# A change to a kernel

A Trainium2 kernel in raw Bass. Each change is traced through the code before it is run; then its result is given, and at the end why.

## The inputs

From the reference program:

~~~python
D_MODEL = 1024
BATCH = 1
SEQ = 512
DEPTH = 1
DEC_BATCH = 8
DEC_SEQ = 16
PAST_LEN = 256
CHUNK = 64
GDN_HEADS = 4
GDN_DK = 128
GDN_DV = 128
CONV_W = 4
SWA_HEADS = 8
SWA_KV_HEADS = 2
SWA_GROUP = SWA_HEADS // SWA_KV_HEADS
SWA_HD = 64
WINDOW = 128
WIN_CHUNKS = WINDOW // CHUNK
N_MEM = 256
XA_HEADS = 4
XA_HD = 128
D_FF = 4 * D_MODEL
N_BRANCH = 3
BRANCH_W = 512
DN_ALPHA = (2.0 * DEPTH) ** 0.25
DN_BETA = (8.0 * DEPTH) ** -0.25
LN_EPS = 1e-5
NORM_EPS = 1e-6
GDN_QK = GDN_HEADS * GDN_DK
GDN_V = GDN_HEADS * GDN_DV
GDN_CONV_CH = 2 * GDN_QK + GDN_V
SWA_Q = SWA_HEADS * SWA_HD
SWA_KV = SWA_KV_HEADS * SWA_HD
XA_Q = XA_HEADS * XA_HD
IN_SPLITS = (GDN_CONV_CH, GDN_HEADS, GDN_HEADS, GDN_V, SWA_Q, SWA_KV, SWA_KV, XA_Q, N_BRANCH * D_MODEL)
D_IN = sum(IN_SPLITS)
kernel_name = 'hybrid_gdn_swa_memxattn_stream_step'
~~~

The reference program's inputs, by name, type and shape:

~~~text
x_prompt: float32 [1, 512, 1024]
x_sample: float32 [8, 16, 1024]
state_gdn_s: float32 [1, 8, 4, 128, 128]
state_gdn_conv: float32 [1, 8, 3, 1536]
cache_swa_k: float32 [1, 8, 128, 2, 64]
cache_swa_v: float32 [1, 8, 128, 2, 64]
cache_mem_k: float32 [1, 8, 256, 4, 128]
cache_mem_v: float32 [1, 8, 256, 4, 128]
mem_prompt: float32 [1, 256, 1024]
w_in: float32 [1, 1024, 6408]
conv_w: float32 [1, 4, 1536]
a_log: float32 [1, 4]
dt_bias: float32 [1, 4]
gdn_norm_w: float32 [1, 128]
attn_sinks: float32 [1, 8]
w_mem_kv: float32 [1, 1024, 1024]
w_branch: float32 [1, 3, 512, 1024]
w_o: float32 [1, 1024, 1024]
ln1_g: float32 [1, 1024]
ln1_b: float32 [1, 1024]
w_up: float32 [1, 1024, 4096]
w_down: float32 [1, 4096, 1024]
ln2_g: float32 [1, 1024]
ln2_b: float32 [1, 1024]
~~~

## The kernel

This version passes the check below. Parts that the changes do not touch are left out, as marked.

~~~python
from contextlib import ExitStack
import numpy as np
import concourse.bass as bass
from concourse import mybir
F32 = mybir.dt.float32
F32R = mybir.dt.float32r
ALU = mybir.AluOpType
ACT = mybir.ActivationFunctionType
AX = mybir.AxisListType
P = 128
DM = 1024
KT = DM // P
NP = 512
NB = 8
ST = 16
TOK = NP + NB * ST
HALF = TOK // 2
TT = TOK // P
H = 4
PAD = 3
SPAN = ST + PAD
QW = NP + PAD + NB * SPAN
CW = QW - PAD
HT = 14
# ... lines 25 to 38 left out
def shape_constants():
# ... lines 40 to 53 left out
    put("nstrict_s", np.where((j < i) & same, -1.0, 0.0))
# ... lines 55 to 58 left out
    row, key = np.arange(P)[:, None] // 64, np.arange(256)[None, :] // 64
    put("win0", np.where(key <= row, 0.0, NEG))
    put("win", np.where((key <= row + 2) & (key >= row), 0.0, NEG))
    x = np.arange(240)[None, :]
    put("snew", np.where((x >= 112) & (x < 128), 0.0, NEG))
    put("tokblk", np.arange(P)[:, None] // ST == np.arange(NB)[None, :])
    return c
def level_count(stage, level, t):
    if stage in ("y", "off"):
        return (TT - 1) * (level - 4) + t
    return TT * (level - 1) + t if level < 4 else 3 * TT + (TT - 1) * (level - 4) + t
ROUNDS = [("norm", _n) for _n in range(16)] + [("gcol", 0)]
for _t in range(TT):
    ROUNDS += [(_x, _t) for _x in ("qk", "grow", "brow", "ktr", "vtr")] + ([("kk", _t - 1)] if _t else [])
ROUNDS += [("kk", TT - 1)] + [("ntr", _t) for _t in range(TT)]
for _l in range(1, 7):
    for _x in ("p", "pt", "x", "xt") if _l < 4 else ("y", "x", "xt"):
        ROUNDS += [(_x, level_count(_x, _l, _t)) for _t in range(TT if _l < 4 else TT - 1)
                   if (_x, _l) not in (("pt", 3), ("x", 6))]
for _t in range(4):
    ROUNDS += [("ks", _t), ("vn", _t), ("go", _t), ("ds", _t)]
ROUNDS += [("kst", 0), ("ks", 4), ("vn", 4), ("go", 4)] + [("ss", _n) for _n in range(8)]
ROUNDS += [("on", _n) for _n in range(8)]
ROUND = {r: _n for _n, r in enumerate(ROUNDS)}
DN_BANKS = 6
NPRE = 14
NFILL = 26 - NPRE
def fill_plan():
    steps, ends, done = {}, [], 0
    for r, (stage, n) in enumerate(ROUNDS):
        if stage == "norm":
            k = FILL_NORM
        elif stage in FILL_FIRST and n in FILL_FIRST[stage]:
# ... lines 92 to 107 stand in the diff
          o_y, o_ps, o_pconv, o_pk, o_pv, o_pm, o_ss, o_sconv, o_skT, o_svT):
    with ExitStack() as ctx:
        base = -(-nc.sbuf_base // 32) * 32
        def place(name, at, cols, dtype=F32):
            return nc.alloc_sbuf_tensor_at(name, [P, cols], dtype, offset=base + 4 * at)
        CST, SMALL, XSB, ARENA, WORK, RING = 0, 2560, 3680, 8800, 33448, 47784
        semaphores = {}
        def sem(name):
            if name not in semaphores:
                semaphores[name] = ctx.enter_context(nc.semaphore(name))
            return semaphores[name]
        cst = place("cst", CST, NCONST)
# ... lines 120 to 123 left out
        x_sb = place("x_sb", XSB, KT * TOK)
        x3 = x_sb[:, :].rearrange("p (k t) -> p k t", k=KT)
        arena = place("arena", ARENA, HT * TOK + 12 * TOK + 12 * QW)
        h_sb = arena[:, 0:HT * TOK]
        h3 = h_sb.rearrange("p (k t) -> p k t", k=HT)
        Q0 = HT * TOK
        qkv3 = arena[:, Q0:Q0 + 12 * TOK].rearrange("p (k t) -> p k t", k=12)
        P0 = Q0 + 12 * TOK
        pad3 = arena[:, P0:P0 + 12 * QW].rearrange("p (k t) -> p k t", k=12)
        work = place("work", WORK, 4 * 2560 + 4096)
        ring = place("ring", RING, 4 * 1024)
        small = place("small", SMALL, 1120)
        def word_parts(name, high, low, words):
            return tuple(place(f"{name}_{x}", at, words, F32R)[:, :] for x, at in (("high", high), ("low", low)))
# ... lines 138 to 140 left out
        fill_w = ([place("fill_w", RING + 4096, DM)[:, :]]
                  + [work[:, 10240 + DM * i:10240 + DM * (i + 1)] for i in range(3)])
        def tiles(ap):
            return ap.rearrange("p (t h x) -> p t h x", h=H, x=P)
        NT = tiles(arena[:, P0:P0 + 2560])
# ... lines 146 to 159 left out
        sq_o = [work[:, 4352 + TOK * i:4352 + TOK * (i + 1)] for i in range(2)]
        sq = [ring[:, 0:TOK], ring[:, 1024:1024 + TOK]]
        rn = [ring[:, 2048:2048 + TOK], ring[:, 3072:3072 + TOK]]
        d_sb = [heads(ring[:, 0:512]), heads(ring[:, 512:1024])]
        eg_sb = [heads(ring[:, 1024:1536]), heads(ring[:, 1536:2048])]
        KB, DEC = X, XT
        S = heads(ring[:, 3072:3584])
        r_sb = heads(ring[:, 3584:4096])
        vn_sb = d_sb[0]
        kst_sb = d_sb[1]
        vm_sb = [ring[:, 1024:2048].rearrange("p (b x) -> p b x", b=NB),
                 ring[:, 2048:3072].rearrange("p (b x) -> p b x", b=NB)]
        taken = [0]
        def sm(n, **shape):
            a = taken[0]
            taken[0] += n
            assert taken[0] <= 1120
# ... lines 177 to 189 left out
        egs = sm(32, h=H)
# ... lines 191 to 193 left out
        stats, mv, rstd, nmr = (list(x) for x in zip(*[(sm(12), sm(2), sm(1), sm(1)) for _ in range(2)]))
        psum = ctx.enter_context(nc.psum_tensor("psum", [P, 4096], F32))
        ps = [psum[:, 512 * i:512 * i + 512] for i in range(8)]
# ... lines 197 to 206 stand in the diff
        sm_sb = [a.rearrange("p (u s) -> p u s", u=2)
                 for a in (work[:, 3072:3584], work[:, 3584:4096], ring[:, 0:512])]
# ... lines 209 to 215 stand in the diff
                         for x, at in (("high", high), ("low", low)))
# ... lines 217 to 223 stand in the diff
        SLOTS = (WORK + 10240 + 3 * RAWN, WORK + 10240)
        raw = [place(f"raw{i}", at, RAWN)[:, :] for i, at in enumerate(SLOTS)]
        w_high, w_low = ([place(f"w{i}_{x}", at + d, RAWN, F32R)[:, :] for i, at in enumerate(SLOTS)]
                         for x, d in (("high", RAWN), ("low", 2 * RAWN)))
        PIECE, PIECES = 4 * P, 24
        piece_raw = [ring[:, PIECE * i:PIECE * (i + 1)] for i in (6, 1)]
        piece_parts = [word_parts(f"piece{i}", RING + (2 + 2 * i) * PIECE, RING + (3 + 2 * i) * PIECE, PIECE)
                       for i in range(2)]
# ... lines 232 to 239 stand in the diff
        hid = [parts("hid0", WORK, WORK + 5120, KT * TOK), parts("hid1", ARENA + 5120, ARENA + P0, KT * TOK)]
        relu = [arena[:, P0 + 5120 + TOK * i:P0 + 5120 + TOK * (i + 1)] for i in range(2)]
        xn = [work[:, 1024 * i:1024 * (i + 1)] for i in range(2)]
        ln2gb = work[:, 2048:4096]
        xn2 = xn + [work[:, 4096 + 1024 * i:5120 + 1024 * i] for i in range(3)]
        merged_sum = place("merged_sum", ARENA + 12 * TOK, TOK)[:, :]
# ... lines 246 to 254 left out
        def cols(ap3, c, n=TOK):
            return ap3[:, bass.ds(c * n, n)]
# ... lines 257 to 266 left out
        def wtile(w, n):
            return w[bass.ds(n, 1), :, :].rearrange("a p x -> (a p) x")
        @block.sync
        def _(sp):
            def load(dst, src, name):
                sp.dma_start(dst, src).then_inc(sem(name), 16)
            for j in range(4):
                c = slice(2 * j * TOK, 2 * (j + 1) * TOK)
                load(x_sb[:, c], xT[:, c], f"x{j}_in")
                if j < 2:
                    load(ring[:, j * 1024:(j + 1) * 1024], w_h[j], f"wa{j}_in")
            load(wab.rearrange("p k x -> p (k x)"), w_ab, "ab_in")
            for dst, src in ((dtb, dt_b.to_broadcast([P, 4])), (alog, a_log.to_broadcast([P, 4])), (nrm, norm_w),
                             (cw_sb, conv_w), (ln1c, ln1), (sinkb, sinks_row.to_broadcast([P, 8])),
                             (sinkc, sinks), (cs_in, conv_s)):
                load(dst, src, "par_in")
            def first_load(i):
                for s in range(2):
                    sp.wait_ge(sem("wa_high"), 2 * i - 1 + s)
                    sp.wait_ge(sem("wa_low"), 2 * i - 1 + s)
                    load(ring[:, s * 1024:(s + 1) * 1024], wtile(w_h, 2 * i + s), f"wa{s}_in")
            first_load(1)
            load(cst[:, :], consts, "cst_in")
            with sp.Fori(2, NPRE // 2) as i:
                first_load(i)
            def fill_load(f):
# ... lines 293 to 296 left out
                load(fill_w[f % 4], w_h[NPRE + f], f"quarter{f % 4}_in")
            for f in range(4):
                fill_load(f)
            sp.wait_ge(sem("cs_out"), 1)
            sp.dma_start(o_pconv, pad3[:, :, NP:NP + PAD]).then_inc(sem("conv_st"), 16)
            sp.dma_start(o_sconv, cs_out).then_inc(sem("conv_st"), 16)
# ... lines 303 to 308 stand in the diff
                sp.dma_start(out, h3[:, c, NP - P:NP]).then_inc(sem("out_st"), 16)
# ... lines 310 to 315 stand in the diff
                sp.wait_ge(sem("ss_out"), n + 1)
# ... lines 317 to 333 stand in the diff
                else:
                    sp.wait_ge(sem("pv_mm"), UNITS.index(("ms", 0, p - 1)) + 1)
                for e in range(2):
                    load(cm[:, e, 0, :], cmkT[2 * p + e], "cm_in")
# ... lines 338 to 352 stand in the diff
            def stream_in(n, slot, src, first=False):
                if not first:
                    sp.wait_ge(sem("high_out"), n - 1)
                    sp.wait_ge(sem("low_out"), n - 1)
                load(raw[slot][:, 0:src.shape[-1]], src, f"raw{slot}_in")
# ... lines 358 to 370 left out
            for j in range(2):
                load(ln2gb[:, j * DM:(j + 1) * DM], ln2[j:j + 1, :].to_broadcast([P, DM]), "ln2_in")
# ... lines 373 to 376 left out
            sp.wait_ge(sem("out_st"), 16 * 7)
            sp.wait_ge(sem("conv_st"), 32)
        @block.tensor
        def _(pe):
            def product3(b0, ksteps, weights, k0, act, start=True, stop=True):
                halves = [(ps[b0][:, 0:HALF], slice(0, HALF)), (ps[b0 + 1][:, 0:HALF], slice(HALF, TOK))]
                for k in range(ksteps):
                    c = slice((k0 + k) * P, (k0 + k + 1) * P)
                    for n, (weight, part) in enumerate(((0, 0), (0, 1), (1, 0))):
                        for out, half in halves:
                            mm = pe.matmul(out, weights[weight][:, c], act[part][:, k, half],
# ... lines 388 to 409 left out
                for k in range(KT):
                    mm = pe.matmul(ps[7][:, t * 8:t * 8 + 8], x3[:, k, t * P:(t + 1) * P], wab[:, k, :],
                                   start=k == 0, stop=k == KT - 1)
# ... lines 413 to 424 stand in the diff
                                pe.wait_ge(sem("fill_out"), f)
                        w = fill_w[f % 4][:, k * P:(k + 1) * P]
                        pe.matmul(ps[6][:, :], w, x3[:, k, 0:NP], start=k == 0, stop=k == KT - 1)
# ... lines 428 to 434 stand in the diff
                r = ROUND[stage, n]
                if r >= DN_BANKS:
                    old, m = ROUNDS[r - DN_BANKS]
                    pe.wait_ge(sem(f"{old}_out"), m + 1)
                return ps[r % DN_BANKS]
            def per_head(stage, t, lhsT, rhs):
                b = heads(bank(stage, t)[:, :])
                for h in range(H):
                    mm = pe.matmul(b[:, h, :], lhsT(h), rhs(h), start=True, stop=True)
                mm.then_inc(sem(f"{stage}_mm"), 1)
            def per_head_transpose(stage, t, src):
                b = heads(bank(stage, t)[:, :])
                for h in range(H):
                    mm = pe.transpose(b[:, h, :], src(h), ident)
                mm.then_inc(sem(f"{stage}_mm"), 1)
# ... lines 450 to 455 left out
            for n in range(8):
                fill_before("norm", 2 * n)
                pe.wait_ge(sem("sq_out"), n + 1)
                for j, c in enumerate((slice(0, NP), slice(NP, TOK))):
# ... lines 460 to 462 left out
            b = bank("gcol", 0)
# ... lines 464 to 470 left out
            fill_before("qk", 0)
# ... lines 472 to 492 left out
            def update(level, t):
# ... lines 494 to 499 left out
                else:
                    pe.wait_ge(sem("xt_out"), level_count("xt", level - 1, t) + 1)
# ... lines 502 to 505 left out
            for level in (1, 2, 3):
                for t in range(TT):
# ... lines 508 to 510 left out
                    else:
                        pe.wait_ge(sem("p_out"), level_count("p", level - 1, t) + 1)
                        pe.wait_ge(sem("pt_out"), level_count("pt", level - 1, t) + 1)
# ... lines 514 to 531 left out
            def new_values(t):
                fill_before("vn", t)
                pe.wait_ge(sem("r_out"), t + 1)
                per_head("vn", t, lambda h: XT[:, t, h, :], lambda h: r_sb[:, h, :])
            for t in range(TT - 1):
                fill_before("ks", t)
                pe.wait_ge(sem("xt_out"), level_count("xt", 6, t) + 1)
# ... lines 539 to 552 left out
                per_head("ds", t, lambda h: KD[:, t, h, :], lambda h: vn_sb[:, h, :])
            pe.wait_ge(sem("s0_in"), 16)
            b = heads(bank("kst", 0)[:, :])
            for h in range(H):
# ... lines 557 to 562 left out
            per_head_transpose("ks", 4, lambda h: kst_sb[:, h, :])
            pe.wait_ge(sem("xt_out"), level_count("xt", 3, 4) + 1)
# ... lines 565 to 567 left out
            b = heads(bank("go", 4)[:, :])
            pe.wait_ge(sem("vn_out"), 5)
            for h in range(H):
# ... lines 571 to 582 left out
                          start=True, stop=True).then_inc(sem("ss_mm"), 1)
            for n in range(4):
                pe.wait_ge(sem("osq_out"), n + 1)
                for j, c in enumerate((slice(0, NP), slice(NP, TOK))):
# ... lines 587 to 607 stand in the diff
                    mm = pe.transpose(b, mkv[:, st, h * P:(h + 1) * P], ident)
            mm.then_inc(sem("mkT_mm"), 1)
            def scores(n):
# ... lines 611 to 620 left out
                if kind == "ws":
                    for e in range(2):
                        j = 2 * m + e
                        for g in range(2):
                            r = slice(64 * g, 64 * g + 64)
                            q = qs_sb[r, j, :, :].rearrange("p m t -> p (m t)")
                            pe.matmul(b[r, e, 0:P], q, ck_sb[r, j, :], start=True, stop=True)
# ... lines 628 to 633 left out
                if kind == "ms":
                    pe.wait_ge(sem("cm_in"), 64 * (m + 1))
                    for e in range(2):
                        for h in range(H):
# ... lines 638 to 642 left out
            def probs_turned(n):
# ... lines 644 to 647 left out
                for u in range(2):
                    for st in range(2):
                        mm = pe.transpose(b[:, (2 * u + st) * P:(2 * u + st + 1) * P],
                                          sm_sb[n % 3][:, u, st * P:(st + 1) * P], ident)
                mm.then_inc(sem("pT_mm"), 1)
            def values(n):
                kind, t, m = UNITS[n]
                pe.wait_ge(sem("pT_out"), n + 1)
                if n >= 1:
                    pe.wait_ge(sem("at_out"), n)
                b, pT = ps[5], pT_sb[n % 2]
                for u in range(2):
# ... lines 660 to 666 stand in the diff
                            mm = pe.matmul(b[:, u * P:(u + 1) * P], mkv[:, st, c:c + P], pT[:, u, st, :], **go)
                    if kind == "ws":
                        for g in range(2):
# ... lines 670 to 676 stand in the diff
                            for st in range(2):
                                c = 512 * st + h * P
                                mm = pe.matmul(b[:, h * 32 + 16 * u:h * 32 + 16 * u + 16],
                                               cm[:, u, 1, c:c + P],
                                               pT[:, u, st, 32 * h + 16 * u:32 * h + 16 * u + 16],
                                               start=st == 0, stop=st == 1)
# ... lines 683 to 698 left out
            pe.wait_ge(sem("ck_in"), 32)
            pe.wait_ge(sem("qs_out"), 1)
            pe.wait_ge(sem("kv_out"), 4)
# ... lines 702 to 713 left out
                    pe.wait_ge(sem("high_out"), n + 1)
                    pe.wait_ge(sem("low_out"), n + 1)
# ... lines 716 to 718 left out
                        pe.wait_ge(sem("at_out"), NU)
# ... lines 720 to 732 left out
                    pe.wait_ge(sem("high_out"), n + 1)
                    pe.wait_ge(sem("low_out"), n + 1)
# ... lines 735 to 741 left out
            def to_tokens(t, done):
                if t >= 2:
                    pe.wait_ge(sem(f"{done}_norm"), t - 1)
# ... lines 745 to 747 left out
                mm.then_inc(sem(f"{done}_turn"), 1)
# ... lines 749 to 778 left out
        def _(dve):
            steps = [0]
            def then_wait(ins):
                steps[0] += 1
                ins.then_inc(sem("dve_step"), 1)
                dve.wait_ge(sem("dve_step"), steps[0])
# ... lines 785 to 851 left out
            def result(stage, n):
                dve.wait_ge(sem(f"{stage}_mm"), n + 1)
                return ps[ROUND[stage, n] % DN_BANKS]
            then_wait(dve.tensor_copy(gcl.rearrange("p t x -> p (t x)"), result("gcol", 0)[:, 0:40]))
# ... lines 856 to 860 left out
                dve.tensor_tensor(NT[:, t], heads(result("kk", t)[:, :]), DEC[:, t], ALU.mult
                                  ).then_inc(sem("kk_out"), 1)
# ... lines 863 to 870 left out
                dve.tensor_tensor(KB[:, t], qkv3[:, 4:8, t * P:(t + 1) * P], heads(result("brow", t)[:, :]),
                                  ALU.mult).then_inc(sem("brow_out"), 1)
# ... lines 873 to 909 left out
            def residual(t):
                b = heads(result("ks", t)[:, :])
                dve.tensor_tensor(r_sb, b, bc(nbeg[:, t, :], P), ALU.mult).then_inc(sem("ks_out"), 1)
                dve.wait_ge(sem("ks_out"), t + 1)
                dve.tensor_tensor(r_sb, r_sb, VB[:, t], ALU.add).then_inc(sem("r_out"), 1)
            for t in range(TT - 1):
                residual(t)
                b = heads(result("ds", t)[:, :])
# ... lines 918 to 928 left out
            for h in range(H):
# ... lines 930 to 936 left out
            stream_states(H - 1)
            for n in range(4):
                dve.wait_ge(sem("on_out"), 2 * n + 2)
                then_wait(dve.reciprocal(rn_o[n % 2], rn_o[n % 2]))
                then_wait(dve.scalar_tensor_tensor(oG[:, n, :], oG[:, n, :], nrm[:, 0:1], rn_o[n % 2],
                                                   ALU.mult, ALU.mult))
                if n == 0:
                    dve.wait_ge(sem("z_out"), 1)
# ... lines 945 to 956 stand in the diff
                                ).then_inc(sem("kv_out"), 1)
            def low_part(n, slot, width=8 * P):
                dve.wait_ge(sem("high_out"), n + 1)
                dve.tensor_tensor(w_low[slot][:, 0:width], raw[slot][:, 0:width], w_high[slot][:, 0:width],
                                  ALU.subtract).then_inc(sem("low_out"), 1)
# ... lines 962 to 1013 left out
            dve.tensor_tensor(op[2][1], oX, op[2][0], ALU.subtract).then_inc(sem("op_out"), 1)
            low_part(1, 1, RAWN)
            def merge(i, first, width=RAWN):
                total = merged_sum
                for s in range(2):
# ... lines 1019 to 1034 left out
                    else:
                        dve.wait_ge(sem("merged_two"), i + 1)
                        dve.tensor_tensor(total, total, gated[s], ALU.add).then_inc(sem("merged_out"), 1)
# ... lines 1038 to 1044 left out
            def residuals(i, n0, name, done, skip_last=False):
                for s in range(2):
# ... lines 1047 to 1059 left out
                    last.then_inc(sem(done), 1)
                    if name == "o":
                        dve.wait_ge(sem(done), 2 * i + s + 1)
# ... lines 1063 to 1066 left out
            then_wait(dve.memset(sg[0][:, 0:1], 0.0))
# ... lines 1068 to 1123 left out
        def _(act):
            steps = [0]
            def then_wait(ins):
                steps[0] += 1
                ins.then_inc(sem("act_step"), 1)
                act.wait_ge(sem("act_step"), steps[0])
            def first_high(i, s, first=False):
                act.wait_ge(sem(f"wa{s}_in"), 16 * (i + 1))
                if not first:
                    act.wait_ge(sem("h_mm"), 2 * i + (s - 1))
                act.copy(wa[s][0], ring[:, s * 1024:(s + 1) * 1024]).then_inc(sem("wa_high"), 1)
            for k in range(KT):
                if k % 2 == 0:
                    act.wait_ge(sem(f"x{k // 2}_in"), 16)
                act.copy(xa[0][:, k], x3[:, k]).then_inc(sem("xa_high"), 1)
                if k in (1, 3):
                    first_high(0, k // 2, first=True)
            def read_tile(i, dst, split):
                act.wait_ge(sem("h_mm"), 2 * i + 2)
                for d, b in halves_of(dst, 2, split):
                    last = act.copy(d, b)
                last.then_inc(sem("h_out_a"), 1)
            def silu(i, s):
                act.wait_ge(sem("conv_out"), 2 * i + (s + 1))
                row = cols(arena[:, Q0:Q0 + 12 * TOK], 2 * i + s)
# ... lines 1149 to 1160 left out
            pad_flat = arena[:, P0:P0 + 12 * QW]
# ... lines 1162 to 1168 left out
            with act.Fori(1, 6) as i:
                odd_tile(i, cols(pad_flat, 2 * i + 1, QW), True)
            odd_tile(6, h3[:, 1, :], False, weights=NPRE > 14)
            for i in range(7, NPRE // 2):
# ... lines 1173 to 1179 stand in the diff
                    act.copy(row[:, 0:NP], ps[6][:, :])
                    act.copy(row[:, NP:TOK], ps[7][:, 0:P]).then_inc(sem("fill_out"), 1)
            def lengths(stage, n, to, used):
                if n >= 2:
                    act.wait_ge(sem(used), n - 1)
                for j, c in enumerate((slice(0, NP), slice(NP, TOK))):
                    read_fills(stage, 2 * n + j)
                    act.wait_ge(sem(f"{stage}_mm"), 2 * n + j + 1)
                    b = ps[ROUND[stage, 2 * n + j] % DN_BANKS][:, 0:c.stop - c.start]
                    act.activation(to[n % 2][:, c], b, ACT.Sqrt, bias=eps[:, 0:1]).then_inc(sem(f"{stage}_out"), 1)
# ... lines 1190 to 1197 left out
            read_fills("gcol", 0)
# ... lines 1199 to 1202 left out
            for t in range(TT):
                read_fills("grow", t)
# ... lines 1205 to 1207 left out
                act.activation(eg_sb[t % 2], heads(ps[ROUND["grow", t] % DN_BANKS][:, :]), ACT.Exp
                               ).then_inc(sem("grow_out"), 1)
                act.activation(DEC[:, t], d_sb[t % 2], ACT.Exp).then_inc(sem("dec_out"), 1)
            def keep(stage, t, dst, after=None):
                read_fills(after or stage, t)
                act.wait_ge(sem(f"{after or stage}_mm"), t + 1)
                act.copy(dst, heads(ps[ROUND[stage, t] % DN_BANKS][:, :])).then_inc(sem(f"{stage}_out"), 1)
            for t in range(TT):
                keep("ntr", t, PW[:, t])
            for level in (1, 2, 3):
                for t in range(TT):
                    if level == 1:
                        act.wait_ge(sem("x0_out"), t + 1)
                    keep("p", level_count("p", level, t), PW[:, t], after="pt" if level < 3 else None)
                if level < 3:
                    for t in range(TT):
                        keep("pt", level_count("pt", level, t), PWT[:, t])
# ... lines 1225 to 1227 left out
            assert read[0] >= 16 - NPRE
            act.wait_ge(sem("h_out_v"), NPRE // 2)
            act.wait_ge(sem("h_out_a"), NPRE // 2)
            act.wait_ge(sem("fill_out"), max(16 - NPRE, 1))
            act.activation(h3[:, 0:4, :], h3[:, 0:4, :], ACT.Silu).then_inc(sem("z_out"), 1)
            for t in range(TT):
                if t == 4:
                    keep("kst", 0, kst_sb)
                keep("vn", t, vn_sb)
                keep("go", t, oG[:, :, t * P:(t + 1) * P])
# ... lines 1238 to 1243 left out
                if n >= 1:
                    lengths("on", n - 1, rn_o, "og_out")
            lengths("on", 3, rn_o, "og_out")
# ... lines 1247 to 1255 stand in the diff
                    act.wait_ge(sem("tile_mm"), n - 1)
                act.copy(w_high[slot][:, 0:width], raw[slot][:, 0:width]).then_inc(sem("high_out"), 1)
            def exponentials(n):
# ... lines 1259 to 1272 left out
            def turned(n):
# ... lines 1274 to 1276 left out
                act.copy(pT_sb[n % 2].rearrange("p u s q -> p (u s q)"), ps[4][:, :]
                         ).then_inc(sem("pT_out"), 1)
            def outputs(n):
# ... lines 1280 to 1283 left out
                if kind == "wp":
                    ins = act.copy(oS[:, m, t * P:(t + 1) * P], b[:, 0:P])
                if kind == "mp":
                    ins = act.copy(oX[:, 2 * m:2 * m + 2, t * P:(t + 1) * P],
                                   b[:, 0:256].rearrange("p (u q) -> p u q", u=2))
                if kind == "ws":
                    ins = act.copy(oS[:, :, c:c + 32].rearrange("p m (e t) -> p m e t", e=2),
# ... lines 1291 to 1293 left out
                ins.then_inc(sem("at_out"), 1)
            def piece_high(n):
                act.wait_ge(sem(f"piece{n % 2}_in"), 16 * (n // 2 + 1))
                if n >= 2:
                    act.wait_ge(sem("piece_mm"), n - 1)
                act.copy(piece_parts[n % 2][0], piece_raw[n % 2]).then_inc(sem("piece_high"), 1)
# ... lines 1300 to 1307 left out
            for n in range(NU + 3):
# ... lines 1309 to 1318 left out
                if n == last_window + 3:
                    act.wait_ge(sem("at_out"), last_window + 1)
                    act.copy(op[1][0], oS).then_inc(sem("oh_out"), 1)
                if n % 3 == 1 and n < PIECES:
                    first_gate(n // 3)
            act.wait_ge(sem("out_st"), 16 * 7)
            act.wait_ge(sem("at_out"), NU)
            act.copy(op[2][0], oX).then_inc(sem("oh_out"), 1)
            high_part(1, 1, 1, RAWN, first=True)
            def gates(i, first, width=RAWN):
# ... lines 1329 to 1340 left out
                act.copy(cols(mp_flat[0], i), merged_sum).then_inc(sem("mh_out"), 1)
# ... lines 1342 to 1351 left out
            for t in range(TT + 1):
                if t < TT:
                    deviation(t, t)
                if t >= 1:
# ... lines 1356 to 1362 left out
                    act.copy(x1[0][:, :, c], y3[:, :, c]).then_inc(sem("x1_high"), 1)
            def relus(i, n0, chunk, first=False):
                for s in range(2):
# ... lines 1366 to 1374 left out
                    act.copy(cols(hid_flat[chunk % 2][0], 2 * i + s), relu[s]).then_inc(sem("hid_high"), 1)
# ... lines 1376 to 1396 left out
        def _(pool):
            with pool.Fori(0, NPRE // 2) as i:
                for s in range(2):
                    pool.wait_ge(sem("wa_high"), 2 * i + (s + 1))
                    pool.tensor_tensor(wa[s][1], ring[:, s * 1024:(s + 1) * 1024], wa[s][0], ALU.subtract
                                       ).then_inc(sem("wa_low"), 1)
            pool.wait_ge(sem("cst_in"), 16)
            def masked(out, src, mask):
                return pool.tensor_tensor(out, src, const(mask).unsqueeze(1).to_broadcast([P, H, P]), ALU.mult)
# ... lines 1406 to 1410 left out
            for level, size in ((4, 16), (5, 32), (6, 64)):
                for t in range(TT - 1):
                    if level == 4:
                        pool.wait_ge(sem("p_mm"), level_count("p", 3, t) + 1)
                    else:
# ... lines 1416 to 1421 stand in the diff
            pool.wait_ge(sem("xo_high"), 1)
            pool.tensor_tensor(xp[1], x3, xp[0], ALU.subtract).then_inc(sem("xo_out"), 1)
            for n in range(PIECES):
# ... lines 1425 to 1431 left out
            pool.tensor_tensor(op[1][1], oS, op[1][0], ALU.subtract).then_inc(sem("xo_out"), 1)
# ... lines 1433 to 1440 left out
def kernel(x_prompt, x_sample, state_gdn_s, state_gdn_conv, cache_swa_k, cache_swa_v, cache_mem_k, cache_mem_v,
           mem_prompt, w_in, conv_w, a_log, dt_bias, gdn_norm_w, attn_sinks, w_mem_kv, w_branch, w_o,
# ... lines 1443 to 1445 left out
    def ktiles(a):
        return a.reshape(a.shape[0] // P, P, -1).transpose(1, 0, 2)
    def coltiles(a):
        k = a.shape[0] // P
        return a.reshape(k, P, -1, P).transpose(2, 1, 0, 3).reshape(-1, P, k * P)
    w_in, w_branch = np.asarray(w_in)[0], np.asarray(w_branch)[0]
    x = np.concatenate([np.asarray(x_prompt)[0], np.asarray(x_sample).reshape(NB * ST, DM)])
# ... lines 1453 to 1460 left out
    up, down = np.asarray(w_up)[0], np.asarray(w_down)[0]
    ffn = {"up": [coltiles(up[:, c * DM:(c + 1) * DM]) for c in range(4)],
           "down": [coltiles(down[c * DM:(c + 1) * DM]) for c in range(4)]}
    ck, cv = (np.asarray(c)[0].reshape(NB, P, P) for c in (cache_swa_k, cache_swa_v))
    cmk, cmv = (np.asarray(c)[0].reshape(NB, 256, H, P) for c in (cache_mem_k, cache_mem_v))
    conv_s = np.asarray(state_gdn_conv)[0].reshape(NB, PAD, 12, P)
    arrays = {
        "xT": ktiles(x.T).reshape(P, -1),
# ... lines 1469 to 1475 stand in the diff
        "w_tiles": np.concatenate([coltiles(np.asarray(w_o)[0])] + [ffn[kind][chunk] for kind, chunk in FFN_ORDER]),
        "conv_w": np.asarray(conv_w)[0].reshape(4, 12, P).transpose(2, 1, 0).reshape(P, -1),
        "conv_s": conv_s.transpose(3, 2, 0, 1).reshape(P, -1),
        "dt_b": np.asarray(dt_bias), "a_log": np.asarray(a_log),
        "norm_w": np.asarray(gdn_norm_w).reshape(P, 1),
        "sinks": np.repeat(np.asarray(attn_sinks).reshape(8), ST).reshape(P, 1),
        "sinks_row": np.asarray(attn_sinks),
        "ln1": np.concatenate([np.asarray(a).reshape(KT, P).T for a in (ln1_g, ln1_b)], axis=1),
        "ln2": np.concatenate([np.asarray(ln2_g), np.asarray(ln2_b)]),
        "s0": np.asarray(state_gdn_s)[0].transpose(2, 1, 0, 3).reshape(P, -1),
        "ckT": ck.transpose(2, 0, 1), "cvT": cv.transpose(2, 0, 1), "cv": cv.transpose(1, 0, 2),
        "cmkT": cmk.transpose(0, 3, 2, 1).reshape(NB, P, -1),
        "cmv": cmv.reshape(NB, 2, P, 512).transpose(0, 2, 1, 3).reshape(NB, P, -1),
        "consts": shape_constants(),
    }
    outs = {"o_y": (TT, P, DM), "o_ps": (P, 512), "o_pconv": (P, 12, PAD), "o_pk": (P, P), "o_pv": (P, P),
            "o_pm": (P, 2, 1024), "o_ss": (P, H * NB * P), "o_sconv": (P, 12 * NB * PAD),
            "o_skT": (P, NB, P), "o_svT": (P, NB, P)}
    nc = bacc.Bacc("TRN2", target_bir_lowering=False, num_devices=1)
    arrays = {k: np.ascontiguousarray(v) for k, v in arrays.items()}
# ... lines 1496 to 1499 left out
    y = r["o_y"].reshape(TOK, DM)
    pm = r["o_pm"].transpose(1, 0, 2).reshape(1, 1, 256, 2, H, P)
    s_kv = [r[k].transpose(1, 2, 0).reshape(1, NB, P, 2, 64) for k in ("o_skT", "o_svT")]
    return (y[:NP].reshape(1, NP, DM), y[NP:].reshape(NB, ST, DM),
            r["o_ps"].reshape(P, H, P).transpose(1, 0, 2).reshape(1, 1, H, P, P),
            r["o_pconv"].transpose(2, 1, 0).reshape(1, 1, PAD, 1536),
            r["o_pk"].T.reshape(1, 1, P, 2, 64), r["o_pv"].T.reshape(1, 1, P, 2, 64),
            pm[..., 0, :, :], pm[..., 1, :, :],
            r["o_ss"].reshape(P, H, NB, P).transpose(2, 1, 0, 3).reshape(1, NB, H, P, P),
            r["o_sconv"].reshape(P, 12, NB, PAD).transpose(2, 3, 1, 0).reshape(1, NB, PAD, 1536),
            s_kv[0], s_kv[1])
~~~

## The check

Each version is built for the chip and then run in the instruction-level simulator with its race detector on. The run must end, and the outputs must be finite and agree with the reference within bounds. A version can fail by a data race, a semaphore race, a deadlock, NaN or inf, wrong values, a read of memory that it has not written, or a refusal by the build. The simulator fills memory that was never written with NaN and refuses most reads of bytes that still belong to an earlier tile.

## Change 1, to the kernel above

~~~diff
--- before.py
+++ after.py
@@ -92,16 +92,17 @@
             k = FILL_FIRST[stage][n]
         else:
             k = FILL_EACH.get(stage, 0)
-        steps[r] = min(k, NFILL * KT - done)
+        steps[r] = min(k, NFILL * KT + 2 * KT - done)
         done += steps[r]
         while len(ends) < done // KT:
             ends.append(r)
-    assert done == NFILL * KT, done
+    assert done == (NFILL + 2) * KT, done
     return steps, ends
 FILL_NORM = 2
-FILL_EACH = {"grow": 2, "brow": 1, "ks": 2, "vn": 3, "go": 2, "ds": 1}
-FILL_FIRST = {"gcol": {0: 4}, "qk": {0: 4}, "ntr": {0: 2}, "p": {0: 2, 5: 1, 10: 1}, "x": {0: 1, 5: 1, 10: 1},
-              "y": {0: 3, 4: 3, 8: 3}}
+FILL_EACH = {"grow": 2, "brow": 1, "ks": 1, "vn": 2, "go": 1}
+FILL_FIRST = {"gcol": {0: 4}, "qk": {0: 4}, "kk": {4: 1}, "ntr": {0: 2}, "p": {0: 3, 5: 2, 10: 2},
+              "x": {0: 1, 5: 1, 10: 1}, "pt": {n: 1 for n in (1, 2, 3, 4, 6, 7, 8, 9)},
+              "xt": {0: 2, 5: 2, 10: 2, 15: 1, 19: 1}, "y": {0: 4, 4: 4, 8: 4}}
 FILL_STEPS, FILL_END = fill_plan()
 def build(nc, xT, memT, w_h, w_ab, w_mem, w_piece, w_mix, w_tiles, conv_w, conv_s, dt_b, a_log, norm_w,
           sinks, sinks_row, ln1, ln2, s0, ckT, cvT, cv, cmkT, cmv, consts,
@@ -197,10 +198,11 @@
         sc_ps = [psum[:, 1024 * i:1024 * i + 1024].rearrange("p (u s) -> p u s", u=2)[:, :, 0:256] for i in range(2)]
         W_Q, W_K, W_V, M_Q = 4, 8, 9, 10
         oG = qkv3[:, 0:4, :]
-        oS = arena[:, P0:P0 + 2560].rearrange("p (m t) -> p m t", m=H)
-        oX = arena[:, P0 + 2560:P0 + 5120].rearrange("p (m t) -> p m t", m=H)
-        vtok = arena[:, P0 + 5120:P0 + 5760].rearrange("p (t x) -> p t x", t=TT)
-        mkv = arena[:, P0 + 5760:P0 + 7808].rearrange("p (s x) -> p s x", s=2)
+        oS = arena[:, P0 + 2560:P0 + 5120].rearrange("p (m t) -> p m t", m=H)
+        oX = arena[:, P0 + 5120:P0 + 7680].rearrange("p (m t) -> p m t", m=H)
+        vtok4 = place("vtok4", RING + 5248, P)[:, :]
+        vtok = [ring[:, 3584 + P * t:3584 + P * (t + 1)] for t in range(4)] + [vtok4]
+        mkv = arena[:, P0:P0 + 2048].rearrange("p (s x) -> p s x", s=2)
         mkT = work[:, 0:1024].rearrange("p (h s) -> p h s", h=H)
         ck_sb = work[:, 1024:2048].rearrange("p (b s) -> p b s", b=NB)
         cv_sb = work[:, 2048:3072].rearrange("p (b s) -> p b s", b=NB)
@@ -209,7 +211,8 @@
         pT_sb = [work[:, 4096 + 512 * i:4608 + 512 * i].rearrange("p (u s q) -> p u s q", u=2, s=2)
                  for i in range(2)]
         qs_sb = place("qs_sb", RING + 4096, 512)[:, :].rearrange("p (b m t) -> p b m t", b=NB, m=4)
-        mem_sb = work[:, 6144:8192].rearrange("p (k t) -> p k t", k=KT)
+        mem_sb = work[:, 0:2048].rearrange("p (k t) -> p k t", k=KT)
+        mem_w = [place("mem_w", RING + 4096, 1024)[:, 512 * i:512 * i + 512] for i in range(2)] + [work[:, 2048:2560]]
         cm = work[:, 10240:14336].rearrange("p (e w x) -> p e w x", e=2, w=2)
         def parts(name, high, low, cols):
             return tuple(place(f"{name}_{x}", at, cols, F32R)[:, :].rearrange("p (k t) -> p k t", t=TOK)
@@ -217,7 +220,7 @@
         xp = parts("x", ARENA + Q0 + 2560, XSB, KT * TOK)
         oh = place("o_high", ARENA, 12 * TOK, F32R)[:, :].rearrange("p (b k t) -> p b k t", b=3, t=TOK)
         op = [(oh[:, br], place(f"o{br}_low", at, 4 * TOK, F32R)[:, :].rearrange("p (k t) -> p k t", t=TOK))
-              for br, at in enumerate((ARENA + Q0, ARENA + P0, ARENA + P0 + 2560))]
+              for br, at in enumerate((ARENA + Q0, ARENA + P0 + 2560, ARENA + P0 + 5120))]
         mp_ = parts("merged", WORK, WORK + 5120, KT * TOK)
         RAWN = 12 * P
         JOBS, TILES = 16, 8 + 2 * FT
@@ -232,8 +235,8 @@
         gate0 = place("gate0", RING + 4608, TOK)[:, :]
         first_sum = place("first_sum", WORK + 5120, KT * TOK)[:, :]
         w_parts = list(zip(w_high, w_low))
-        sg = [arena[:, P0 + 5120 + TOK * i:P0 + 5120 + TOK * (i + 1)] for i in range(2)]
-        gated = [arena[:, P0 + 6400 + TOK * i:P0 + 6400 + TOK * (i + 1)] for i in range(2)]
+        sg = [arena[:, P0 + TOK * i:P0 + TOK * (i + 1)] for i in range(2)]
+        gated = [arena[:, P0 + TOK * (i + 2):P0 + TOK * (i + 3)] for i in range(2)]
         y_flat = arena[:, 0:KT * TOK]
         y3 = y_flat.rearrange("p (k t) -> p k t", k=KT)
         x1 = parts("x1", XSB, ARENA + Q0 + 2560, KT * TOK)
@@ -303,6 +306,14 @@
             for f in range(4, NFILL):
                 fill_load(f)
             sp.wait_ge(sem("fill_mm"), NFILL)
+            sp.wait_ge(sem("y_mm"), 12)
+            def mem_load(m):
+                if m >= 3:
+                    sp.wait_ge(sem("mem_mm"), m - 2)
+                load(mem_w[m % 3], w_mem[m], f"quarter{m % 3}_in")
+            load(mem_sb.rearrange("p k t -> p (k t)"), memT, "mem_in")
+            for m in range(3):
+                mem_load(m)
             load(S0.rearrange("p h b v -> p (h b v)"), s0, "s0_in")
             sp.wait_ge(sem("fill_out"), NFILL)
             for out, c in ((o_pk, W_K), (o_pv, W_V)):
@@ -310,6 +321,8 @@
             for out, old, c in ((o_skT, ckT, W_K), (o_svT, cvT, W_V)):
                 sp.dma_start(out[:, :, P - ST:], stream(h3[:, c, :])).then_inc(sem("out_st"), 16)
                 sp.dma_start(out[:, :, 0:P - ST], old[:, :, ST:]).then_inc(sem("out_st"), 16)
+            for m in range(3, 2 * KT):
+                mem_load(m)
             sp.wait_ge(sem("ds_out"), 4)
             sp.dma_start(o_ps, S.rearrange("p h x -> p (h x)")).then_inc(sem("ps_st"), 16)
             for n in range(8):
@@ -317,17 +330,12 @@
                 h, b = n // 2, n % 2 * 4
                 sp.dma_start(o_ss[:, (h * NB + b) * P:(h * NB + b + 4) * P],
                              S0[:, h, b:b + 4, :].rearrange("p b v -> p (b v)")).then_inc(sem("ss_st"), 16)
+            sp.wait_ge(sem("mem_mm"), 2 * KT)
             sp.wait_ge(sem("ss_mm"), 8)
-            sp.wait_ge(sem("r_out"), 5)
-            sp.wait_ge(sem("ps_st"), 16)
-            load(mem_sb.rearrange("p k t -> p (k t)"), memT, "mem_in")
-            for k in range(KT):
-                if k >= 4:
-                    sp.wait_ge(sem("mem_mm"), k - 3)
-                load(ring[:, (k % 4) * 1024:(k % 4 + 1) * 1024], w_mem[k], f"quarter{k % 4}_in")
-                if k == 3:
-                    load(ck_sb, ckT, "ck_in")
-                    load(cv_sb, cv, "ck_in")
+            load(ck_sb, ckT, "ck_in")
+            load(cv_sb, cv, "ck_in")
+            sp.wait_ge(sem("mkv_out"), 4)
+            sp.dma_start(o_pm, mkv).then_inc(sem("out_st"), 16)
             def cache_load(p):
                 if p == 0:
                     sp.wait_ge(sem("ss_st"), 16 * 8)
@@ -338,15 +346,13 @@
                     load(cm[:, e, 1, :], cmv[2 * p + e], "cm_in")
             for n in range(PIECES):
                 if n == 0:
-                    sp.wait_ge(sem("mem_mm"), KT)
+                    sp.wait_ge(sem("ps_st"), 16)
                 if n >= 2:
                     sp.wait_ge(sem("piece_high"), n - 1)
                     sp.wait_ge(sem("piece_low"), n - 1)
                 load(piece_raw[n % 2], w_piece[n], f"piece{n % 2}_in")
                 if n == 1:
                     cache_load(0)
-                    sp.wait_ge(sem("mkv_out"), 4)
-                    sp.dma_start(o_pm, mkv).then_inc(sem("out_st"), 16)
                 for p in range(1, 4):
                     if n == min(UNITS.index(("ms", 0, p - 1)) + 4, PIECES - 1):
                         cache_load(p)
@@ -413,12 +419,29 @@
             mm.then_inc(sem("ab_mm"), 1)
             with pe.Fori(1, NPRE // 2) as i:
                 h_tiles(i)
+            def memory_step(half, k):
+                m = KT * half + k
+                if m == 0:
+                    pe.wait_ge(sem("mem_in"), 16)
+                pe.wait_ge(sem(f"quarter{m % 3}_in"), 16 * (len(range(m % 3, NFILL, 4)) + m // 3 + 1))
+                if k == 0:
+                    pe.wait_ge(sem("fill_out"), NFILL)
+                    if half:
+                        pe.wait_ge(sem("mkv_out"), 2)
+                for st in range(2):
+                    mm = pe.matmul(ps[6 + st][:, :], mem_sb[:, k, st * P:(st + 1) * P], mem_w[m % 3],
+                                   start=k == 0, stop=k == KT - 1)
+                mm.then_inc(sem("mem_mm"), 1)
             filled = [0, 0]
             def fill_before(stage, n):
                 r = ROUND[stage, n]
                 while filled[1] <= r:
                     for _ in range(FILL_STEPS[filled[1]]):
                         f, k = divmod(filled[0], KT)
+                        filled[0] += 1
+                        if f >= NFILL:
+                            memory_step(f - NFILL, k)
+                            continue
                         if k == 0:
                             pe.wait_ge(sem(f"quarter{f % 4}_in"), 16 * (f // 4 + 1))
                             if f:
@@ -428,7 +451,6 @@
                         mm = pe.matmul(ps[7][:, 0:P], w, x3[:, k, NP:TOK], start=k == 0, stop=k == KT - 1)
                         if k == KT - 1:
                             mm.then_inc(sem("fill_mm"), 1)
-                        filled[0] += 1
                     filled[1] += 1
             def bank(stage, n):
                 fill_before(stage, n)
@@ -587,21 +609,12 @@
                     b = bank("on", 2 * n + j)
                     pe.matmul(b[:, 0:c.stop - c.start], const("mean"), sq_o[n % 2][:, c], start=True,
                               stop=True).then_inc(sem("on_mm"), 1)
-            pe.wait_ge(sem("on_out"), 8)
-            pe.wait_ge(sem("mem_in"), 16)
-            for k in range(KT):
-                pe.wait_ge(sem(f"quarter{k % 4}_in"), 16 * (len(range(k % 4, NFILL, 4)) + k // 4 + 1))
-                for st in range(2):
-                    for half in range(2):
-                        mm = pe.matmul(ps[2 * st + half][:, :], mem_sb[:, k, st * P:(st + 1) * P],
-                                       ring[:, (k % 4) * 1024 + half * 512:(k % 4) * 1024 + half * 512 + 512],
-                                       start=k == 0, stop=k == KT - 1)
-                mm.then_inc(sem("mem_mm"), 1)
+            pe.wait_ge(sem("mkv_out"), 4)
             for t in range(TT):
                 b = ps[6 + t // 4][:, (t % 4) * P:(t % 4 + 1) * P]
                 mm = pe.transpose(b, h3[:, W_V, tok(t)], ident)
             mm.then_inc(sem("vtok_mm"), 1)
-            pe.wait_ge(sem("mkv_out"), 4)
+            pe.wait_ge(sem("on_out"), 8)
             for h in range(H):
                 for st in range(2):
                     b = ps[4 + h // 2][:, (h % 2) * 256 + st * P:(h % 2) * 256 + st * P + P]
@@ -660,7 +673,7 @@
                     for st in range(2):
                         go = dict(start=st == 0, stop=st == 1)
                         if kind == "wp":
-                            mm = pe.matmul(b[64 * u:64 * u + 64, 0:P], vtok[:, max(t - 1, 0) + st, 64 * u:64 * u + 64],
+                            mm = pe.matmul(b[64 * u:64 * u + 64, 0:P], vtok[max(t - 1, 0) + st][:, 64 * u:64 * u + 64],
                                            pT[:, u, st, :], **go)
                         if kind == "mp":
                             c = 512 + (2 * m + u) * P
@@ -670,7 +683,7 @@
                             r = slice(64 * g, 64 * g + 64)
                             pe.matmul(b[r, u * 64:u * 64 + 64], cv_sb[:, 2 * m + u, r], pT[:, u, 0, r],
                                       start=True, stop=False)
-                            mm = pe.matmul(b[r, u * 64:u * 64 + 64], vtok[:, 4, r], pT[:, u, 1, r],
+                            mm = pe.matmul(b[r, u * 64:u * 64 + 64], vtok[4][:, r], pT[:, u, 1, r],
                                            start=False, stop=True)
                     if kind == "ms":
                         for h in range(H):
@@ -945,12 +958,9 @@
                 dve.tensor_tensor(oG[:, n, :], oG[:, n, :], h3[:, n, :], ALU.mult).then_inc(sem("og_out"), 1)
             dve.wait_ge(sem("og_out"), 4)
             dve.sem_inc(sem("gdn_end"), 1)
-            dve.wait_ge(sem("mem_mm"), KT)
-            for st in range(2):
-                dve.tensor_copy(mkv[:, st, 0:512], ps[2 * st][:, :]).then_inc(sem("mkv_out"), 1)
             dve.wait_ge(sem("vtok_mm"), 1)
-            dve.tensor_copy(vtok[:, 0:4, :].rearrange("p t x -> p (t x)"), ps[6][:, :]).then_inc(sem("kv_out"), 1)
-            dve.tensor_copy(vtok[:, 4, :], ps[7][:, 0:P]).then_inc(sem("kv_out"), 1)
+            dve.tensor_copy(ring[:, 3584:4096], ps[6][:, :]).then_inc(sem("kv_out"), 1)
+            dve.tensor_copy(vtok4, ps[7][:, 0:P]).then_inc(sem("kv_out"), 1)
             dve.wait_ge(sem("mkT_mm"), 1)
             for j in range(2):
                 dve.tensor_copy(mkT[:, 2 * j:2 * j + 2, :].rearrange("p h s -> p (h s)"), ps[4 + j][:, :]
@@ -1173,7 +1183,15 @@
                 odd_tile(i, h3[:, 2 * (i - 6) + 1, :], False, weights=i + 1 < NPRE // 2, silus=False)
             read = [0]
             def read_fills(stage, n):
-                while read[0] < NFILL and FILL_END[read[0]] <= ROUND[stage, n]:
+                while read[0] < NFILL + 2 and FILL_END[read[0]] <= ROUND[stage, n]:
+                    if read[0] >= NFILL:
+                        half = read[0] - NFILL
+                        read[0] += 1
+                        act.wait_ge(sem("mem_mm"), KT * (half + 1))
+                        for st in range(2):
+                            act.copy(mkv[:, st, 512 * half:512 * half + 512], ps[6 + st][:, :]
+                                     ).then_inc(sem("mkv_out"), 1)
+                        continue
                     row = h3[:, NPRE - 12 + read[0], :]
                     read[0] += 1
                     act.wait_ge(sem("fill_mm"), read[0])
@@ -1247,9 +1265,6 @@
             act.copy(xp[0], x3).then_inc(sem("xo_high"), 1)
             act.wait_ge(sem("gdn_end"), 1)
             act.copy(op[0][0], oG).then_inc(sem("xo_high"), 1)
-            act.wait_ge(sem("mem_mm"), KT)
-            for st in range(2):
-                act.copy(mkv[:, st, 512:1024], ps[2 * st + 1][:, :]).then_inc(sem("mkv_out"), 1)
             def high_part(n, slot, arrived, width=8 * P, first=False):
                 act.wait_ge(sem(f"raw{slot}_in"), 16 * arrived)
                 if not first:
@@ -1416,6 +1431,7 @@
                         pool.wait_ge(sem("y_mm"), level_count("y", level - 1, t) + 1)
                     masked(PWT[:, t], NT[:, t], f"off{size}").then_inc(sem("off_out"), 1)
             pool.wait_ge(sem("fill_out"), NFILL)
+            pool.wait_ge(sem("mem_mm"), 2 * KT)
             for m in range(4):
                 last = pool.tensor_copy(qs_sb[:, :, m, :], stream(h3[:, W_Q + m, :]))
             last.then_inc(sem("qs_out"), 1)
@@ -1469,7 +1485,7 @@
         "memT": ktiles(np.asarray(mem_prompt)[0].T).reshape(P, -1),
         "w_h": coltiles(np.concatenate([w_in[:, :1536], w_z, w_qs[:, order], w_ks, w_vs, w_qx], axis=1)),
         "w_ab": ktiles(w_a).reshape(P, -1),
-        "w_mem": np.asarray(w_mem_kv)[0].reshape(KT, P, 2 * 512),
+        "w_mem": np.asarray(w_mem_kv)[0].reshape(KT, P, 2, 512).transpose(2, 0, 1, 3).reshape(2 * KT, P, 512),
         "w_piece": np.concatenate([gate[0], branch[0]], axis=2).reshape(KT, P, 3, 4 * P
                                                                         ).transpose(0, 2, 1, 3).reshape(-1, P, 4 * P),
         "w_mix": np.stack([np.concatenate([branch[b], gate[b]], axis=2) for b in (1, 2)], 1).reshape(-1, P, 12 * P),
~~~

### Trace

1. The hunks in order.
- `fill_plan` now plans `NFILL*KT + 2*KT` = 96+16 = 112 steps, with new `FILL_EACH` and `FILL_FIRST`.
- oS moves to P0+2560, oX to P0+5120 and mkv to P0. vtok goes to ring 3584:4096 plus `vtok4` at RING+5248.
- mem_sb moves to work 0:2048. mem_w has three slots: two at RING+4096, one at work 2048:2560.
- The op low halves follow oS and oX. sg and gated move to P0..P0+2560.
- SP: mem loads now begin before s0, use quarter0..2, and are paced by `mem_mm`. The ck/cv loads and o_pm also move, and piece 0 waits on `ps_st`.
- PE: `memory_step` is added in banks 6 and 7. The old memory loop goes, and the `on_out` wait comes later.
- DVE: the mkv copies go and vtok is written in the ring. ACT: `read_fills` copies mkv. Pool: a wait on `mem_mm` 16. Host: w_mem is reordered.

2. Plan arithmetic. norm gives 32, gcol 36, qk0 40. Five grow/brow pairs give 55, kk4 56, ntr0 58. p0 gives 61 and pt1..4 give 65. x0 66, xt0 68, p5 70, pt6..9 74, x5 75, xt5 77, p10 79, x10 80, xt10 82, y0 86, xt15 87, y4 91, xt19 92, y8 96. All the keys name rounds that exist: pt is absent from level 3 on (10 and up), x only at level 6. So all 96 fill steps end at round y8. Then each t adds ks 1, vn 2, go 1: t=0..3 gives 16, total 112. The assert holds, FILL_END[12] is go 1 and FILL_END[13] is go 3.

3. Can the denser fills deadlock PE on `fill_out`? Fill 7 ends at 64, pt3. The pt4 step starts fill 8 and waits `fill_out` 8. ACT's `keep("p", 3, after="pt")` calls `read_fills("pt",3)` before its own wait, and its earlier waits are for pt 0..2, already issued. Fill 9 ends at x10, and xt10 starts fill 10. ACT's p keeps of level 3 are rounds before x10; the next ACT call is in lines left out, but any later call reads the fill before it waits for a product. In round y4, fill 10 ends and fill 11 starts; an ACT call at or after y4 serves it likewise, the first printed being `keep("vn",0)`. No cycle shows.

4. First memory step, at ks 0, m=0. PE waits `mem_in`, quarter0 and `fill_out` 12. SP loads after `fill_mm` 12 and `y_mm` 12; PE issued all twelve y products before ks 0. ACT reads fill 11 at the latest at `keep("vn",0)`, before `vn_mm`. SP then needs only `fill_out` 12 before `mem_load(3)`.

5. Semaphore values. The fills put 3 loads on each quarter. m=0 waits 16*(3+0+1)=64, m=7 (quarter1) 16*(3+2+1)=96, m=15 (quarter0) 16*(3+5+1)=144; six memory loads on quarter0 after three fills make 144. Can two loads on one quarter overlap? `mem_load(m)` waits `mem_mm` m-2, so step m-3, which needed the slot's earlier load, has finished. That wait also closes the overwrite of the slot.

6. Middle trip, m=8, before ks 2: `mkv_out` 2. ACT reaches it in `keep("go",1)`, which waits `mem_mm` 8 and copies before waiting for go 1. The steps of half 0 are before go 1 on PE, so it closes. Half 1 ends before go 3; ACT copies in `keep("go",3)`, giving `mkv_out` 4.

7. PSUM. The rounds use `r % DN_BANKS`, banks 0..5; memory uses 6 and 7 after `fill_out` 12. Each bank holds one group, with start at k=0 and stop at k=7, so no other start clears its bits. The vtok transposes into 6 and 7 wait `mkv_out` 4. The mkT transposes into 4 and 5 still follow `on_out` 8.

8. Bytes of mem_w and mem_sb. mem_w[0:2] lies on fill_w[0]; `fill_mm` 12 frees it. qs_sb lies on mem_w[0], and Pool now waits `mem_mm` 16. gate0 lies on mem_w[1], and its work follows pieces that SP loads after `mem_mm` 16. work 0:2560 held a solver tile whose name is in lines left out. `y_mm` 12 is the point where PWT, the operand masked for y and rewritten by Pool only after `y_mm`, is dead; the identity of the tile is not decidable here.

9. mkv on NT. The last printed reader is Pool's `masked(PWT[:, t], NT[:, t], ...)`; off feeds y, y precedes the memory steps, and ACT waits on `mem_mm`. The pconv store reads pad3, but NT overwrote those bytes earlier in the passing kernel.

10. Removed waits on SP: `r_out` 5 and the early `ps_st`. `ss_mm` 8 remains; PE issues vn 4 after waiting `r_out` 5 and before the ss products, and the Trainium skill's TensorE page states that matmuls complete in program order. Thus ck and cv may land. Piece 0 writes ring 3072:3584, which is S, and waits `ps_st` 16. Piece 1 writes kst_sb, read before `ss_mm`.

11. vtok on r_sb: the last read is vn 4 on PE, and DVE waits `vtok_mm`. Pieces cover ring 512:3584 and sm_sb takes 0:512, so 3584:4096 is free. vtok4 at 5248 begins where gate0 (4608+640) ends.

12. sg and gated now overlie mkv. ACT waits `out_st` 112 and `at_out` NU before gates; out_st totals 2+4+1 = 7 stores, so o_pm is covered. oS and oX are disjoint from them. relu at P0+5120 now meets op[2] low, which was read by mix products long before the FFN products that feed relu. sg[0] under hid[1] low: its memset precedes the FFN.

13. Space: 47784+5376 = 53160 words, 212640 bytes plus base. The Trainium skill gives 224 KiB less 16 KiB, 212992, leaving 352 bytes. The earlier end was 212128. The base is not printed, so the total cannot be closed.

14. `place("mem_w", ...)` sits inside the comprehension and so runs twice with one name and address. Whether the builder minds is unknown; the bytes are identical.

15. Layout: w_mem becomes (2, KT, P, 512), so m = 8*half+k, and mkv columns 512*half match. Operands are SBUF fp32, N=512, one bank each.

16. Nothing printed fails. The riskiest new accesses are the mem_sb and mem_w[2] loads over work 0:2560 during the solver's tail, closed as far as visible by `sp.wait_ge(sem("y_mm"), 12)`; next come the repeated name and the 352 bytes. The forecast is a pass.

Verdict before the run: it passes the check (chance of passing: 73 in 100).

### Result

The version failed with a data race.

~~~text
RaceCondition: Single-core race (core 0)
WRITE(w0_low_78) without proper synchronization with prior op READ(ring_53) which is PE instruction #2608, but this WRITE is only synchronized with PE instructions through #2603.
Prior Instruction I-3180 :  PE Matmult wait:S[at_out]>=28 out=[dt.float32@psum_set+2560:[[4096, 64], [1, 128]]] in=[dt.float32@work_52_set+4096:[[14336, 128], [1, 128]], dt.float32@ring_53_set+3840:[[4096, 128], [1, 64]]] start_tensor_calc=True stop_tensor_calc=False tile_size=(128, 64) tile_position=(0, 0) 
Current Instruction I-6722 : DVE TensorTensor wait:S[high_out]>=1 out=[dt.float32r@w0_low_78_set:[[1536, 128], [1, 1536]]] in=[dt.float32@raw0_74_set:[[1536, 128], [1, 1536]], dt.float32r@w0_high_76_set:[[1536, 128], [1, 1536]]] op=AluOpType.subtract  update:S[low_out]++1
~~~

## Trying a fix

The DVE writes `w0_low` while the PE may still read `ring` from column 3840, which is `vtok[2]`, in a `values` product of unit 28, kind "wp". The DVE has seen the PE only through #2603; the read is #2608. Slot 0 starts at `WORK + 10240 + 3 * RAWN` = 48296, ring word 512, so `w0_low` spans ring words 3584 to 5120. The change put `vtok` 0 to 3 on 3584:4096, all inside it, and `low_part` waits only on `high_out`. `vtok4` at 5248 is clear. A repair needs bytes that live until the last window unit. `P0 + 2048` to `P0 + 2560` lies between `mkv` and `oS`, held the last tile of `NT`, and is next overwritten by `gated[1]`. A later wait in `low_part` could block on DVE work in left-out lines.

~~~diff
--- before.py
+++ after.py
@@ -202,5 +202,5 @@
         oX = arena[:, P0 + 5120:P0 + 7680].rearrange("p (m t) -> p m t", m=H)
         vtok4 = place("vtok4", RING + 5248, P)[:, :]
-        vtok = [ring[:, 3584 + P * t:3584 + P * (t + 1)] for t in range(4)] + [vtok4]
+        vtok = [arena[:, P0 + 2048 + P * t:P0 + 2048 + P * (t + 1)] for t in range(4)] + [vtok4]
         mkv = arena[:, P0:P0 + 2048].rearrange("p (s x) -> p s x", s=2)
         mkT = work[:, 0:1024].rearrange("p (h s) -> p h s", h=H)
@@ -960,5 +960,5 @@
             dve.sem_inc(sem("gdn_end"), 1)
             dve.wait_ge(sem("vtok_mm"), 1)
-            dve.tensor_copy(ring[:, 3584:4096], ps[6][:, :]).then_inc(sem("kv_out"), 1)
+            dve.tensor_copy(arena[:, P0 + 2048:P0 + 2560], ps[6][:, :]).then_inc(sem("kv_out"), 1)
             dve.tensor_copy(vtok4, ps[7][:, 0:P]).then_inc(sem("kv_out"), 1)
             dve.wait_ge(sem("mkT_mm"), 1)
~~~

The four tiles fill exactly 512 words, so no space total or semaphore count moves. `NT[:, 4]` is dead once the `vtok_mm` wait passes. The DVE writes `gated` only after `op[2][1]`, which likely waits for the ACT copy of `oX` behind `at_out` NU. The risk is a left-out tile on those words, or a later fault in the moved `sg`, `gated` or low halves that the race hid. A pass is likely. Chance of passing: 83 in 100.

The patched version passed the check.

The run confirms that the overlap was the fault and shows no second one behind it, though the patched version was not run on a chip. The patch cures the race by giving the four tiles other bytes, and it adds no wait. Both hunks move the same tiles, so they belong together. The trip through the ring is given up for tiles 0 to 3; `vtok4` keeps its place. The try rests in part on left-out lines: the wait that keeps `gated[1]` behind the last read of the new words is not printed, nor is every other tile that may lie there. Neither caused a fault in the run.

## Why change 1 failed

Two engines that share bytes in SBUF need a wait between the last read and the next write, or separate bytes. The rule comes from the message and the code's addresses. In the passing kernel `vtok` stood at P0+5120 in the arena, and the low half of slot 0 met no live V values.

The Trainium skill's architecture page says that engines run in parallel and are ordered only by semaphores, so a chip could also put residual weights into the attention output (not run).

The trace in hindsight. Step 11 went wrong: "Pieces cover ring 512:3584 and sm_sb takes 0:512, so 3584:4096 is free." It took the pieces and `sm_sb` as the ring's only later tenants. The lines for `SLOTS`, `raw`, `w_high` and `w_low` are addressed from WORK, but slot 0 starts at WORK+14848, past the end of `work`, whose length is 14336. It therefore lies wholly in the ring and beyond, with raw0 at ring 512:2048 and w0_high at 2048:3584 before the low half.

Step 16's "Nothing printed fails" is therefore false, since the lines that decide the overlap are printed. It also ranked the wrong accesses as riskiest: the loads of `mem_sb` and `mem_w[2]`, which together cover work 0:2560, the repeated name `mem_w` and the 352 spare bytes. The patched version keeps all three and passed, so none of them was an obstacle. The recount of the fill plan to 112 steps, the quarter values and the seven `out_st` stores stand.

To carry over. When a change moves a long-lived tile into a hand-placed arena, add up in one coordinate every `place` and every slice whose range reaches it, including those addressed from another base, and for each overlap find what orders the earlier buffer's last use before the later buffer's first write.
